# A change to a kernel

A Trainium2 kernel in Tile. Each change is traced through the code before it is run; then its result is given, and at the end why.

## The inputs

From the reference program:

~~~python
D_MODEL = 1024
BATCH = 1
SEQ = 2048
DEPTH = 2
N_A_LAYERS = DEPTH // 2
N_B_LAYERS = DEPTH - N_A_LAYERS
SSM_EXPAND = 2
D_INNER = SSM_EXPAND * D_MODEL
SSM_HEAD_DIM = 64
SSM_HEADS = D_INNER // SSM_HEAD_DIM
SSM_GROUPS = 4
SSM_HPG = SSM_HEADS // SSM_GROUPS
D_STATE = 128
CONV_WIDTH = 4
CONV_CH = D_INNER + 2 * SSM_GROUPS * D_STATE
SSM_IN = D_INNER + CONV_CH + SSM_HEADS
CHUNK = 128
ATT_HEADS = 16
KV_HEADS = 4
HEAD_DIM = 64
Q_PER_KV = ATT_HEADS // KV_HEADS
ATT_WIDTH = ATT_HEADS * HEAD_DIM
KV_WIDTH = KV_HEADS * HEAD_DIM
WINDOW = 128
BLOCK = WINDOW
ROPE_THETA = 10000.0
PLE_DIM = 256
EPS = 1e-6
kernel_name = 'yoco_ssd_swa_sink_hybrid'
_drawn_inputs = setup_inputs
def setup_inputs(seed: int = 0) -> dict:
    key = jax.random.key(seed)
    ks = jax.random.split(key, 24)
    f32 = jnp.float32
    def nrm(k, shape, scale):
        return jax.random.normal(k, shape, f32) * scale
    dt0 = jnp.exp(jax.random.uniform(ks[7], (N_A_LAYERS, SSM_HEADS), f32, np.log(1e-3), np.log(1e-1)))
    offs = jax.random.randint(ks[3], (BATCH, 1), 0, 1024, jnp.int32)
    return {
        'x': nrm(ks[0], (BATCH, SEQ, D_MODEL), 1.0),
        'p': nrm(ks[1], (DEPTH, BATCH, SEQ, PLE_DIM), 1.0),
        'positions': (offs + jnp.arange(SEQ, dtype=jnp.int32)[None, :]).astype(jnp.int32),
        'ssm_norm_w': 1.0 + nrm(ks[2], (N_A_LAYERS, D_MODEL), 0.05),
        'ssm_in_w': nrm(ks[4], (N_A_LAYERS, D_MODEL, SSM_IN), D_MODEL ** -0.5),
        'ssm_conv_w': nrm(ks[5], (N_A_LAYERS, CONV_WIDTH, CONV_CH), CONV_WIDTH ** -0.5),
        'ssm_conv_b': nrm(ks[6], (N_A_LAYERS, CONV_CH), 0.02),
        'ssm_dt_bias': dt0 + jnp.log(-jnp.expm1(-dt0)),
        'ssm_a_log': jnp.log(jax.random.uniform(ks[8], (N_A_LAYERS, SSM_HEADS), f32, 1.0, 16.0)),
        'ssm_d': 1.0 + nrm(ks[9], (N_A_LAYERS, SSM_HEADS), 0.1),
        'ssm_gnorm_w': 1.0 + nrm(ks[10], (N_A_LAYERS, D_INNER), 0.05),
        'ssm_out_w': nrm(ks[11], (N_A_LAYERS, D_INNER, D_MODEL), D_INNER ** -0.5),
        'kv_norm_w': 1.0 + nrm(ks[12], (D_MODEL,), 0.05),
        'kv_w': nrm(ks[13], (D_MODEL, 2 * KV_WIDTH), D_MODEL ** -0.5),
        'k_norm_w': 1.0 + nrm(ks[14], (HEAD_DIM,), 0.05),
        'attn_norm_w': 1.0 + nrm(ks[15], (N_B_LAYERS, D_MODEL), 0.05),
        'attn_in_w': nrm(ks[16], (N_B_LAYERS, D_MODEL, 2 * ATT_WIDTH), D_MODEL ** -0.5),
        'q_norm_w': 1.0 + nrm(ks[17], (N_B_LAYERS, HEAD_DIM), 0.05),
        'attn_sinks': nrm(ks[18], (N_B_LAYERS, ATT_HEADS), 0.5),
        'attn_out_w': nrm(ks[19], (N_B_LAYERS, ATT_WIDTH, D_MODEL), ATT_WIDTH ** -0.5),
        'ple_norm_w': 1.0 + nrm(ks[20], (DEPTH, D_MODEL), 0.05),
        'ple_gate_w': nrm(ks[21], (DEPTH, D_MODEL, D_MODEL), D_MODEL ** -0.5),
        'ple_proj_w': nrm(ks[22], (DEPTH, PLE_DIM, D_MODEL), 0.5 * PLE_DIM ** -0.5),
    }
def setup_inputs(seed=0):
    import zlib
    import numpy as np
    out = dict(_drawn_inputs(seed))
    spreads = {}
    factors = {'ssm_conv_b': 2.765,
     'kv_norm_w': 8.0,
     'k_norm_w': 8.0,
     'attn_norm_w': 8.0,
     'q_norm_w': 8.0,
     'attn_sinks': 200.0,
     'ple_norm_w': 8.0}
    for name, (base, spread) in spreads.items():
        noise = np.random.default_rng([zlib.crc32(name.encode()), seed]).standard_normal(out[name].shape)
        drawn = base * np.exp(spread * noise) if base else spread * noise
        out[name] = __import__('jax').numpy.asarray(drawn.astype(out[name].dtype))
    for name, factor in factors.items():
        out[name] = (out[name] * factor).astype(out[name].dtype)
    return out
~~~

## The kernel

This version passes the check below. Parts that the changes do not touch are left out, as marked.

~~~python
import math
from contextlib import ExitStack
import concourse.bass as bass
import concourse.tile as tile
from concourse import mybir
from concourse.masks import make_identity
from concourse._compat import with_exitstack
F32 = mybir.dt.float32
F32R = mybir.dt.float32r
I32 = mybir.dt.int32
AF = mybir.ActivationFunctionType
ALU = mybir.AluOpType
AX = mybir.AxisListType
PSUM = bass.MemoryType.PSUM
DRAM = bass.MemoryType.DRAM
EPS = 1e-6
NEG = -1.0e30
RSQRT_SEED = 1597463007.0
# ... lines 19 to 31 stand in the diff
    nc = tc.nc
    NB = xT.shape[0]
    T = 512
    NS = NB * 4
# ... lines 36 to 60 stand in the diff
        ti = t.bitcast(I32)
        nc.vector.tensor_scalar(ti, x.bitcast(I32), 1, None, op0=ALU.logical_shift_right)
        nc.vector.tensor_scalar(y.bitcast(I32), ti, -1.0, RSQRT_SEED, op0=ALU.mult, op1=ALU.add)
        for _ in range(3):
            nc.vector.scalar_tensor_tensor(t, y, -0.5, y, op0=ALU.mult, op1=ALU.mult)
# ... lines 66 to 73 stand in the diff
        nc.vector.tensor_scalar(x, rb[:, 0:4], 1.0 / n, EPS, op0=ALU.mult, op1=ALU.add)
        y = rsqrt_newton(pool, x, 4, "rms")
# ... lines 76 to 82 stand in the diff
    class Stream:
        def __init__(self, pool, stage, seq, ahead):
            self.pool, self.stage, self.seq, self.ahead = pool, stage, seq, ahead
            self.ready, self.at = [], 0
        def _load(self):
            i, scale, nk = self.seq[self.at]
            self.at += 1
            raw = self.stage.tile([128, 1024], F32, tag="ws", name=f"ws{self.at}")
            nc.sync.dma_start(raw, wts[i])
            w = self.pool.tile([128, 2, 1024], F32R, tag="w", name=f"w{self.at}")
            if scale is None:
                split(w[:, 0, :], w[:, 1, :], raw)
            else:
                m = 1024 // nk
                for k in range(nk):
                    sl = slice(k * m, k * m + m)
                    sc = scale[:, k : k + 1]
                    nc.scalar.activation(w[:, 0, sl], raw[:, sl], AF.Copy, scale=sc)
                    nc.vector.scalar_tensor_tensor(w[:, 1, sl], raw[:, sl], sc, w[:, 0, sl].bitcast(F32),
                                                   op0=ALU.mult, op1=ALU.subtract)
            self.ready.append(w)
        def get(self, i):
# ... lines 105 to 173 stand in the diff
            t = lambda n: one.tile([128, 128], F32, tag=n, name=n)
            e, s, s2, q = t("spe"), t("sps"), t("sp2"), t("spq")
            dt = one.tile([128, 128], F32, tag="dt", name=f"dt{b}", bufs=2)
# ... lines 177 to 182 left out
            nc.vector.tensor_tensor(s2, s, s, op=ALU.mult)
            nc.vector.tensor_scalar(q, s2, 1.0 / 15, None, op0=ALU.mult)
            for d in (13, 11, 9, 7, 5, 3):
# ... lines 186 to 192 stand in the diff
            nc.tensor.matmul(pm[:, 0:128], tri, dA, start=True, stop=True)
            nc.tensor.matmul(pm[:, 128:256], ones, dA, start=True, stop=True)
            nc.tensor.matmul(pm[:, 256:384], dA, tri, start=True, stop=True)
            ac = one.tile([128, 128], F32, tag="ac", name=f"ac{b}", bufs=2)
# ... lines 197 to 206 left out
            R = one.tile([32, 1024], F32R, tag="R", name=f"R{b}")
            for i in range(2):
                nc.gpsimd.dma_start(R[16 * i : 16 * i + 16].rearrange("q (r i) -> q r i", r=8), at[:, i])
            DT[b] = (dt, ac, wend, cdec, R)
# ... lines 211 to 224 stand in the diff
                ps = gemm()
                raw = tp.tile([128, T + 3], F32, tag="raw", name="raw")
                nc.gpsimd.tensor_copy(raw[:, 0:3], carry[:, ch])
                nc.scalar.copy(raw[:, 3 : T + 3], ps)
                nc.gpsimd.tensor_copy(carry[:, ch], raw[:, T : T + 3])
                acc = tp.tile([128, T], F32, tag="acc", name="acc")
                tap = lambda j: cw[:, 4 * ch + j : 4 * ch + j + 1]
                nc.scalar.activation(acc, ps, AF.Identity, scale=tap(3), bias=cw[:, 96 + ch : 97 + ch])
                for j in (2, 1, 0):
# ... lines 234 to 245 stand in the diff
            for t in (4, 5, 0, 1, 2, 3):
                steps.append(lambda t=t: conv(t))
            for t in range(4):
                steps.append(lambda t=t: zz(t))
            if g == 2 and b + 1 < NB:
                steps.insert(4, lambda: norm_in(b + 1))
            return steps
        def ssd_steps(n):
            b, g = divmod(n, 4)
            xbc, sz = X.pop(n)
            dt, ac, wend, cdec, R = DT[b]
            st8 = {}
            def prep(c):
                cs = slice(c * 128, c * 128 + 128)
# ... lines 260 to 269 stand in the diff
                nc.vector.tensor_tensor(xw, xt, wend[:, col].unsqueeze(2).broadcast_to((128, 8, 64)), op=ALU.mult)
                bt = sp.tile([128, 128], F32, tag="bt", name="bt")
                nc.scalar.copy(bt, bc[:, 0:128])
                cbm = sp.tile([128, 128], F32, tag="cbm", name="cbm")
# ... lines 274 to 276 left out
            def half(c, hf):
                cs = slice(c * 128, c * 128 + 128)
                xdt, xw, bt, cbm, y = st8[c]
                ab = pa.tile([128, 4, 128], F32, tag="abc", name="abc", bufs=2)
# ... lines 281 to 283 left out
                ea = sp.tile([128, 4, 128], F32, tag="ea", name="ea")
                nc.scalar.activation(ea, ab, AF.Exp)
                seg = sp.tile([128, 4, 128], F32, tag="seg", name="seg")
                for h in range(4):
# ... lines 288 to 294 stand in the diff
                        h = 4 * hf + 2 * t + r
                        o = y[64 * r : 64 * r + 64, 2 * hf + t, :]
# ... lines 297 to 301 left out
            def fin(c):
                cs = slice(c * 128, c * 128 + 128)
                col = slice(c * 32 + 8 * g, c * 32 + 8 * g + 8)
                xdt, xw, bt, cbm, y = st8.pop(c)
                st = pa.tile([128, 512], F32, tag="st", name="st")
                nc.tensor.matmul(st, bt, xw.rearrange("p a b -> p (a b)"), start=True, stop=True)
                pv = prev[:, g].rearrange("p (a b) -> p a b", a=8)
                nc.vector.tensor_tensor(pv, pv, cdec[:, col].unsqueeze(2).broadcast_to((128, 8, 64)), op=ALU.mult)
# ... lines 310 to 339 stand in the diff
                if ib >= len(B) or (ia < len(A) and ia * len(B) <= ib * len(A)):
                    A[ia]()
                    ia += 1
                else:
                    B[ib]()
# ... lines 345 to 355 stand in the diff
        pg = sb.enter_context(tc.tile_pool(name="pgb", bufs=3, space=PSUM))
        pa = sb.enter_context(tc.tile_pool(name="pab", bufs=1, space=PSUM))
        def t2k(name, dt=F32):
            return t2.tile([128, T], dt, tag="t2k", name=name)
        mask = bc.tile([128, 256], F32, name="mask")
        nc.gpsimd.memset(mask, 0.0)
        nc.gpsimd.affine_select(out=mask, in_=mask, pattern=[[1, 256]], compare_op=ALU.is_ge, fill=NEG, base=-1,
                                channel_multiplier=-1)
# ... lines 364 to 370 stand in the diff
        nc.vector.tensor_copy(posf, posi)
        csd = dram.tile([2, 128, NS, 32], F32, name="csd")
        cosr = t2k("cosr")[:, 0 : NS * 32].rearrange("p (s f) -> p s f", f=32)
        sinr = t2k("sinr")[:, 0 : NS * 32].rearrange("p (s f) -> p s f", f=32)
# ... lines 375 to 400 left out
        nc.sync.dma_start(csd[0], cosr)
        nc.sync.dma_start(csd[1], sinr)
# ... lines 403 to 467 stand in the diff
                t = 2 * i + j
                ps = pg.tile([128, T], F32, tag="g", name="o1")
                mm3(ps, w, K8[:4], Y1[b], slice(128 * j, 128 * j + 128))
                nc.vector.tensor_tensor(H[b][:, t], ps, H[b][:, t], op=ALU.add)
        class Sq:
            def __init__(self):
                self.acc = None
            def add(self, src):
                if self.acc is None:
                    self.acc = t2.tile([128, T], F32, tag="sqa", name="sqa", bufs=1)
                    nc.scalar.activation(self.acc, src, AF.Square)
                    return
# ... lines 480 to 504 stand in the diff
        def rope_pair(ps, r, cos, sin, s0):
            qn = t2k("qn")
            q4 = qn.rearrange("p (g d) -> p g d", d=64)
            nc.vector.tensor_tensor(q4, ps.rearrange("p s (h d) -> p (s h) d", d=64),
# ... lines 509 to 511 left out
            bcast = lambda x, n: x[:, s0 : s0 + 2].unsqueeze(2).broadcast_to((128, 2, 4, n))
# ... lines 513 to 518 left out
        def tok_unit(a):
            w2 = [ws.get(0) for _ in range(2)]
            res = []
            for sp_ in range(2):
                ps = pg.tile([128, 2, 256], F32, tag="g", name="tk")
                for s in range(2):
                    tok = slice((2 * sp_ + s) * 128, (2 * sp_ + s) * 128 + 128)
                    for k in range(8):
                        w = w2[k // 4].rearrange("p i (k m) -> p i k m", k=4)[:, :, k % 4]
                        for j, (x, y) in enumerate(((0, 0), (0, 1), (1, 0))):
                            nc.tensor.matmul(ps[:, s], a[k][:, x, tok], w[:, y], start=k == 0 and j == 0,
# ... lines 530 to 544 stand in the diff
            raw = bc.tile([128, 2, 4, 32], F32, tag="tabr", name=pre + "r")
            for i in range(2):
                nc.sync.dma_start(raw[:, i], csd[i, :, 4 * b : 4 * b + 4])
            cr, sr = raw[:, 0], raw[:, 1]
# ... lines 549 to 554 left out
        def attention(b, a, qts, oraw):
            par = a % 2
            ph = slice(64 * par, 64 * par + 64)
            for s in range(4):
                qT = qts[s]
                keys = slice(s * 128, s * 128 + 256)
                P = t4.tile([128, 4, 256], F32, tag="t4k", name="P")
                mx = sm.tile([128, 4], F32, tag="mx", name="mx")
                for hh in range(2):
                    sc = pa.tile([128, 2, 256], F32, tag="sc", name="sc", bufs=2)
# ... lines 565 to 571 left out
                sink = vc("sink", 4 * a, 4)
# ... lines 573 to 586 left out
                pv = pa.tile([128, T], F32, tag="pv", name="pv")
                for kh in range(2):
# ... lines 589 to 592 left out
                    nc.scalar.copy(ptS, pt.rearrange("p h q -> p (h q)"))
                    nc.tensor.matmul(pv[ph, :], VV[:, s + kh, 64 * a : 64 * a + 64], ptS, start=kh == 0, stop=kh == 1)
                nc.scalar.copy(oraw[ph, :, s * 128 : s * 128 + 128],
                               pv[ph, :].rearrange("p (h q) -> p h q", h=4))
# ... lines 597 to 633 stand in the diff
                nc.vector.memset(VV[:, 0], 0.0)
            else:
                nc.scalar.copy(KT[:, :, 0:128], KT[:, :, 512:640].bitcast(F32))
# ... lines 637 to 643 stand in the diff
                for j in range(2):
                    nc.scalar.copy(kd[:, :, j], kr)
                kl = t2k("kl", F32R)
# ... lines 647 to 654 left out
                pt = pa.tile([128, 2, 2, 128], F32R, tag="tr", name="klp", bufs=2)
                for s in range(2):
                    for pr in range(2):
                        nc.tensor.transpose(pt[:, pr, s], kl[:, s * 256 + pr * 128 : s * 256 + pr * 128 + 128], identr)
# ... lines 659 to 671 stand in the diff
                    qr = rope_pair(pss[i], r[:, 8 * i : 8 * i + 8], cq, sq, 2 * i)
                    qs = t4.tile([128, 8, 2, 64], F32R, tag="t4k", name="qs")
                    nc.scalar.copy(qs[:, :, hi], qr)
                    nc.vector.tensor_tensor(qs[:, :, lo], qr, qs[:, :, hi].bitcast(F32), op=ALU.subtract)
                    for s in range(2):
# ... lines 677 to 707 stand in the diff
    x = f("x")[0]
    S = x.shape[0]
    NB = S // 512
# ... lines 711 to 714 left out
    xT = chan(x)
    pT = np.stack([chan(p[0]), chan(p[1])])
    pos = np.ascontiguousarray(np.asarray(i["positions"])[0].reshape(S // 128, 128).T)
    def tiles(w, m):
        k, n = w.shape
        a = w.reshape(k // 128, 128, n // m, m).transpose(2, 1, 0, 3)
        nk = k // 128
# ... lines 722 to 725 left out
    cols = []
# ... lines 727 to 740 left out
    vec = np.zeros((128, NV), np.float32)
# ... lines 742 to 764 left out
def kernel(**inputs):
# ... lines 766 to 771 left out
    for n, a in arrays.items():
        feeds[f"in_{n}"] = a
        args.append(nc.dram_tensor(f"in_{n}", a.shape, mybir.dt.from_np(a.dtype), kind="ExternalInput").ap())
    nb = arrays["xT"].shape[0]
    args.append(nc.dram_tensor("out_h", (nb, 128, 8, 512), F32, kind="ExternalOutput").ap())
# ... lines 777 to 780 left out
~~~

## The check

Each version is built for the chip and then run in the instruction-level simulator with its race detector on. The run must end, and the outputs must be finite and agree with the reference within bounds. A version can fail by a data race, a semaphore race, a deadlock, NaN or inf, wrong values, a read of memory that it has not written, or a refusal by the build. The simulator fills memory that was never written with NaN and refuses most reads of bytes that still belong to an earlier tile. Tile gives a tile its slot at its first write; tiles of one tag take their slots in the order in which the code first writes them, while other ready work may be reordered; a deadlock over slots is found when the kernel is built.

## Change 1, to the kernel above

~~~diff
--- before.py
+++ after.py
@@ -19,13 +19,14 @@
 _V = {}
 _off = 0
 for _n, _w in (
-    ("convw", 96), ("convb", 24), ("ssmn", 8), ("plen", 16), ("kvn", 8), ("atn", 8), ("dsk", 16),
-    ("gnw", 16), ("dtb", 1), ("alog", 32), ("sink", 16), ("qnw", 64), ("knw", 64), ("invf", 32),
+    ("convw", 96), ("convb", 24), ("ssmn", 8), ("dsk", 16), ("gnw", 16), ("dtb", 1), ("alog", 32),
+    ("plen", 16), ("kvn", 8), ("atn", 8), ("sink", 16), ("qnw", 64), ("knw", 64), ("invf", 32),
 ):
     _V[_n] = (_off, _off + _w)
     _off += _w
 NV = _off
-WB = 2
+NVA = _V["plen"][0]
+NACT = 20
 W_IN, W_O1, W_O2, W_G0, W_P0, W_KV, W_Q, W_GT, W_AO, W_G1, W_P1, W_END = 0, 40, 48, 56, 64, 66, 70, 78, 86, 94, 102, 104
 @with_exitstack
 def trunk(ctx: ExitStack, tc: tile.TileContext, xT, pT, pos, wts, wdt, vec, out):
@@ -36,25 +37,18 @@
     cst = ctx.enter_context(tc.tile_pool(name="cst", bufs=1))
     dram = ctx.enter_context(tc.tile_pool(name="dram", bufs=1, space=DRAM))
     ydr = [dram.tile([128, 16, T], F32, tag=f"y{b}", name=f"ydr{b}") for b in range(NB)]
-    V = cst.tile([128, NV], F32, name="V")
-    nc.sync.dma_start(V, vec)
+    V = cst.tile([128, NV - NVA], F32, name="V")
+    nc.sync.dma_start(V, vec[:, NVA:])
+    VA = []
     def vc(name, i=0, n=1):
         o = _V[name][0] + i
-        return V[:, o : o + n]
+        return VA[0][:, o : o + n] if o < NVA else V[:, o - NVA : o - NVA + n]
     ident = cst.tile([128, 128], F32, name="ident")
     make_identity(nc, ident)
     identr = cst.tile([128, 128], F32R, name="identr")
     nc.vector.tensor_copy(identr, ident)
     ones = cst.tile([128, 128], F32, name="ones")
     nc.vector.memset(ones, 1.0)
-    tri = cst.tile([128, 128], F32, name="tri")
-    nc.gpsimd.memset(tri, 1.0)
-    nc.gpsimd.affine_select(out=tri, in_=tri, pattern=[[1, 128]], compare_op=ALU.is_ge, fill=0.0,
-                            base=0, channel_multiplier=-1)
-    cw = cst.tile([128, 120], F32, name="cw")
-    nc.vector.tensor_scalar(cw, V[:, _V["convw"][0] : _V["convb"][1]], 0.5, None, op0=ALU.mult)
-    gnw = cst.tile([128, 16], F32, name="gnw")
-    nc.vector.tensor_scalar(gnw, vc("gnw", 0, 16), 0.5, None, op0=ALU.mult)
     def rsqrt_newton(pool, x, n, tag):
         y = pool.tile([128, n], F32, tag=tag + "y", name=tag + "y")
         t = pool.tile([128, n], F32, tag=tag + "t", name=tag + "t")
@@ -66,8 +60,8 @@
             nc.vector.tensor_tensor(t, t, x, op=ALU.mult)
             nc.vector.scalar_tensor_tensor(y, t, 1.5, y, op0=ALU.add, op1=ALU.mult)
         return y
-    def rms_bcast(pool, psum, tag, acc, n):
-        rb = psum.tile([128, T], F32, tag=tag, name="rb")
+    def rms_bcast(pool, psum, tag, acc, n, want_y=False, **kw):
+        rb = psum.tile([128, T], F32, tag=tag, name="rb", **kw)
         for s in range(4):
             nc.tensor.matmul(rb[:, s : s + 1], acc[:, s * 128 : s * 128 + 128], ones[:, 0:1], start=True, stop=True)
         x = pool.tile([128, 4], F32, tag="rmsx", name="rmsx")
@@ -76,7 +70,7 @@
         for s in range(4):
             nc.tensor.matmul(rb[:, s * 128 : s * 128 + 128], y[:, s : s + 1].broadcast_to((128, 128)), ident,
                              start=True, stop=True)
-        return rb
+        return (rb, y) if want_y else rb
     def split(hi, lo, src):
         nc.scalar.activation(hi, src, AF.Copy)
         nc.vector.tensor_tensor(lo, src, hi.bitcast(F32), op=ALU.subtract)
@@ -105,69 +99,123 @@
             while self.at < len(self.seq) and len(self.ready) < 1 + self.ahead:
                 self._load()
             return self.ready.pop(0)
-    def mm3(ps, w, a, ks, first, last, mcol=128):
+    def wview(w, nk):
+        return w.rearrange("p i (k m) -> p i k m", k=nk)
+    def mm3(ps, w, ks, act, cols=slice(0, 128), first=True, last=True):
         n = len(ks)
         for j, (kw, ka) in enumerate(ks):
             for r, (p, q) in enumerate(((0, 0), (0, 1), (1, 0))):
-                nc.tensor.matmul(ps, w[p][:, kw, :], a[q][:, ka, :], start=first and j == 0 and r == 0,
+                nc.tensor.matmul(ps, w[:, p, kw, cols], act[ka][:, q], start=first and j == 0 and r == 0,
                                  stop=last and j == n - 1 and r == 2)
+    K8 = [(k, k) for k in range(8)]
+    wp = ctx.enter_context(tc.tile_pool(name="wp", bufs=3))
+    wst = ctx.enter_context(tc.tile_pool(name="wst", bufs=2))
+    hp = ctx.enter_context(tc.tile_pool(name="hp", bufs=2))
+    ap = ctx.enter_context(tc.tile_pool(name="ap", bufs=NACT))
+    def act_tiles(n, name, dt=F32R):
+        return [ap.tile([128, 2, T], dt, tag="act", name=f"{name}{k}") for k in range(n)]
+    def seq():
+        r = [(W_IN + i, None, 8) for b in range(NB) for i in range(40)]
+        r += [(W_O2 + t, None, 8) for t in range(8)]
+        kvn, atn = vc("kvn", 0, 8), vc("atn", 0, 8)
+        for b in range(NB):
+            nxt = [(W_O1 + i, None, 4) for i in range(4)] if b + 1 < NB else []
+            for t in range(8):
+                if t % 2 == 0:
+                    if b == 0:
+                        r.append((W_O1 + t // 2, None, 4))
+                    r.append((W_O1 + 4 + t // 2, None, 4))
+                if b > 0:
+                    r.append((W_O2 + t, None, 8))
+            for t in range(8):
+                if t % 4 == 0:
+                    r.append((W_P0 + t // 4, None, 2))
+                r.append((W_G0 + t, None, 8))
+            r += nxt[0:2]
+            r += [(W_KV + i, kvn[:, 4 * (i % 2) : 4 * (i % 2) + 4], 4) for i in range(4)]
+            for pr in range(2):
+                r += [(W_Q + 4 * pr + i, atn[:, 4 * (i % 2) : 4 * (i % 2) + 4], 4) for i in range(4)]
+                r += [(W_GT + 4 * pr + i, atn, 8) for i in range(4)]
+            r += nxt[2:4]
+            r += [(W_AO + i, None, 8) for i in range(8)]
+            for t in range(8):
+                if t % 4 == 0:
+                    r.append((W_P1 + t // 4, None, 2))
+                r.append((W_G1 + t, None, 8))
+        return r
+    ws = Stream(wp, wst, seq(), 2)
+    H = {}
+    Y1 = {}
+    def load_h(b):
+        h = hp.tile([128, 8, T], F32, tag="h", name=f"h{b}")
+        for k in range(0, 8, 4):
+            nc.sync.dma_start(h[:, k : k + 4], xT[b, :, k : k + 4])
+        H[b] = h
     with ExitStack() as sa:
-        wp = sa.enter_context(tc.tile_pool(name="wa", bufs=3))
-        wst = sa.enter_context(tc.tile_pool(name="wsa", bufs=2))
-        up = sa.enter_context(tc.tile_pool(name="ua", bufs=1))
-        xp = sa.enter_context(tc.tile_pool(name="xa", bufs=2))
         tp = sa.enter_context(tc.tile_pool(name="ta", bufs=2))
         sp = sa.enter_context(tc.tile_pool(name="sa", bufs=2))
         one = sa.enter_context(tc.tile_pool(name="oa", bufs=1))
         pg = sa.enter_context(tc.tile_pool(name="pga", bufs=2, space=PSUM))
         pa = sa.enter_context(tc.tile_pool(name="paa", bufs=1, space=PSUM))
+        VA.append(one.tile([128, NVA], F32, name="VA"))
+        nc.sync.dma_start(VA[0], vec[:, :NVA])
+        tri = one.tile([128, 128], F32, name="tri")
+        nc.gpsimd.memset(tri, 1.0)
+        nc.gpsimd.affine_select(out=tri, in_=tri, pattern=[[1, 128]], compare_op=ALU.is_ge, fill=0.0,
+                                base=0, channel_multiplier=-1)
+        cw = one.tile([128, 120], F32, name="cw")
+        nc.vector.tensor_scalar(cw, VA[0][:, _V["convw"][0] : _V["convb"][1]], 0.5, None, op0=ALU.mult)
+        gnw = one.tile([128, 16], F32, name="gnw")
+        nc.vector.tensor_scalar(gnw, vc("gnw", 0, 16), 0.5, None, op0=ALU.mult)
         aneg = one.tile([128, 32], F32, name="aneg")
         nc.scalar.activation(aneg, vc("alog", 0, 32), AF.Exp)
         nc.vector.tensor_scalar(aneg, aneg, -1.0, None, op0=ALU.mult)
         sel = one.tile([32, 16], F32R, name="sel")
         nc.vector.tensor_tensor(sel, ident[0:32, 0:16], ident[0:32, 16:32], op=ALU.add)
         dtw = one.tile([128, 2, 8, 32], F32R, name="dtw")
-        dtr = one.tile([128, 8, 32], F32, name="dtr")
+        dtr = wst.tile([128, 1024], F32, tag="ws", name="dtr")[:, 0:256].rearrange("p (k m) -> p k m", k=8)
         nc.sync.dma_start(dtr, wdt)
         split(dtw[:, 0], dtw[:, 1], dtr)
         carry = one.tile([128, 24, 3], F32, name="carry")
         nc.gpsimd.memset(carry, 0.0)
         prev = one.tile([128, 4, 512], F32, name="prev")
         nc.gpsimd.memset(prev, 0.0)
-        ws = Stream(wp, wst, [(W_IN + i, None, 8) for b in range(NB) for i in range(40)], 2)
         U = {}
         DT = {}
+        def load_split(views, src):
+            for k, a in enumerate(views):
+                raw = tp.tile([128, T], F32, tag="th", name="ld")
+                nc.sync.dma_start(raw, src[:, k])
+                split(a[:, 0], a[:, 1], raw)
+            return views
         XS = {}
         def norm_in(b):
-            x = up.tile([128, 8, T], F32, tag="x", name=f"x{b}")
+            x = hp.tile([128, 8, T], F32, tag="h", name=f"x{b}")
             for k in range(8):
                 nc.sync.dma_start(x[:, k], xT[b, :, k])
-            acc = None
+            acc = tp.tile([128, T], F32, tag="gacc", name="sqa")
             for k in range(8):
+                if k == 0:
+                    nc.scalar.activation(acc, x[:, k], AF.Square)
+                    continue
                 q = tp.tile([128, T], F32, tag="th", name="sq")
                 nc.scalar.activation(q, x[:, k], AF.Square)
-                if acc is None:
-                    acc = tp.tile([128, T], F32, tag="sqa", name="sqa", bufs=1)
-                    nc.gpsimd.tensor_copy(acc, q)
-                else:
-                    nc.gpsimd.tensor_tensor(acc, acc, q, op=ALU.add)
-            rb = rms_bcast(tp, pa, "xt", acc, 1024)
+                nc.gpsimd.tensor_tensor(acc, acc, q, op=ALU.add)
+            rb = rms_bcast(tp, pa, "abc", acc, 1024, bufs=2)
             for k in range(8):
                 nc.vector.scalar_tensor_tensor(x[:, k], x[:, k], vc("ssmn", k), rb, op0=ALU.mult, op1=ALU.mult)
             XS[b] = x
         def make_u(b):
-            u = up.tile([128, 2, 8, T], F32R, tag="u", name=f"u{b}")
-            x = XS.pop(b)
+            u, x = act_tiles(8, f"u{b}_"), XS.pop(b)
             for k in range(8):
-                split(u[:, 0, k], u[:, 1, k], x[:, k])
+                split(u[k][:, 0], u[k][:, 1], x[:, k])
             U[b] = u
         def dt_path(b):
-            make_u(b)
             u = U[b]
             ps = pg.tile([128, T], F32, tag="g", name="dtps")
-            mm3(ps[0:32, :], (dtw[:, 0], dtw[:, 1]), (u[:, 0], u[:, 1]), [(k, k) for k in range(8)], True, True)
-            dts = one.tile([32, T], F32, tag="dts", name="dts")
-            nc.scalar.activation(dts, ps[0:32, :], AF.Identity, bias=V[0:32, _V["dtb"][0] : _V["dtb"][1]])
+            mm3(ps[0:32, :], dtw, K8, u, slice(0, 32))
+            dts = tp.tile([128, T], F32, tag="th", name="dts")[0:32, :]
+            nc.scalar.activation(dts, ps[0:32, :], AF.Identity, bias=VA[0][0:32, _V["dtb"][0] : _V["dtb"][1]])
             pt = pa.tile([128, T], F32, tag="xt", name="dtt")
             for c in range(4):
                 nc.tensor.transpose(pt[:, c * 32 : c * 32 + 32], dts[:, c * 128 : c * 128 + 128], ident[0:32, 0:32])
@@ -186,7 +234,7 @@
                 nc.vector.scalar_tensor_tensor(q, q, 1.0 / d, s2, op0=ALU.add, op1=ALU.mult)
             nc.vector.scalar_tensor_tensor(q, q, 1.0, s, op0=ALU.add, op1=ALU.mult)
             nc.vector.scalar_tensor_tensor(dt, q, 2.0, dt, op0=ALU.mult, op1=ALU.add)
-            dA = t("dA")
+            dA = t("spe")
             nc.vector.tensor_tensor(dA.rearrange("p (c h) -> p c h", c=4), dt.rearrange("p (c h) -> p c h", c=4),
                                     aneg.unsqueeze(1).broadcast_to((128, 4, 32)), op=ALU.mult)
             pm = pa.tile([128, T], F32, tag="xt", name="dtm")
@@ -211,14 +259,14 @@
         X = {}
         def gemm_steps(n):
             b, g = divmod(n, 4)
-            xbc = xp.tile([128, 6, T], F32, tag="xbc", name=f"xbc{n}")
-            sz = xp.tile([128, 4, T], F32, tag="sz", name=f"sz{n}")
+            if g == 0:
+                make_u(b)
+            tl = act_tiles(5, f"x{n}_", F32)
+            xbc, sz = tl[0:3], tl[3:5]
             X[n] = (xbc, sz)
             def gemm():
-                w = ws.get(0)
                 ps = pg.tile([128, T], F32, tag="g", name="g")
-                wk = [w[:, i].rearrange("p (k m) -> p k m", k=8) for i in range(2)]
-                mm3(ps, wk, (U[b][:, 0], U[b][:, 1]), [(k, k) for k in range(8)], True, True)
+                mm3(ps, wview(ws.get(0), 8), K8, U[b])
                 return ps
             def conv(t):
                 ch = (4 * g + t) if t < 4 else (16 + g if t == 4 else 20 + g)
@@ -234,12 +282,12 @@
                     nc.vector.scalar_tensor_tensor(acc, raw[:, j : j + T], tap(j), acc, op0=ALU.mult, op1=ALU.add)
                 th = tp.tile([128, T], F32, tag="th", name="th")
                 nc.scalar.activation(th, acc, AF.Tanh)
-                nc.vector.scalar_tensor_tensor(xbc[:, t], th, 1.0, acc, op0=ALU.add, op1=ALU.mult)
+                nc.vector.scalar_tensor_tensor(xbc[t // 2][:, t % 2], th, 1.0, acc, op0=ALU.add, op1=ALU.mult)
             def zz(t):
                 ps = gemm()
                 th = tp.tile([128, T], F32, tag="th", name="th")
                 nc.scalar.activation(th, ps, AF.Tanh, scale=0.5)
-                nc.vector.scalar_tensor_tensor(sz[:, t], th, 1.0, ps, op0=ALU.add, op1=ALU.mult)
+                nc.vector.scalar_tensor_tensor(sz[t // 2][:, t % 2], th, 1.0, ps, op0=ALU.add, op1=ALU.mult)
             steps = []
             if g == 0:
                 steps.append(lambda: dt_path(b))
@@ -260,10 +308,10 @@
                 col = slice(c * 32 + 8 * g, c * 32 + 8 * g + 8)
                 xt = pa.tile([128, 8, 64], F32, tag="xt", name="xt")
                 for t in range(4):
-                    nc.tensor.transpose(xt[:, 2 * t : 2 * t + 2].rearrange("p a b -> p (a b)"), xbc[:, t, cs], ident)
+                    nc.tensor.transpose(xt[:, 2 * t : 2 * t + 2].rearrange("p a b -> p (a b)"), xbc[t // 2][:, t % 2, cs], ident)
                 bc = pa.tile([128, 256], F32, tag="bc", name="bc")
-                nc.tensor.transpose(bc[:, 0:128], xbc[:, 4, cs], ident)
-                nc.tensor.matmul(bc[:, 128:256], xbc[:, 4, cs], xbc[:, 5, cs], start=True, stop=True)
+                nc.tensor.transpose(bc[:, 0:128], xbc[2][:, 0, cs], ident)
+                nc.tensor.matmul(bc[:, 128:256], xbc[2][:, 0, cs], xbc[2][:, 1, cs], start=True, stop=True)
                 xdt = sp.tile([128, 8, 64], F32, tag="xdt", name="xdt")
                 nc.vector.tensor_tensor(xdt, xt, dt[:, col].unsqueeze(2).broadcast_to((128, 8, 64)), op=ALU.mult)
                 xw = sp.tile([128, 8, 64], F32, tag="xw", name="xw")
@@ -288,7 +336,7 @@
                     hc = c * 32 + 8 * g + 4 * hf + h
                     nc.scalar.activation(seg[:, h], ab[:, h], AF.Relu, scale=-1.0, bias=ac[:, hc : hc + 1])
                 nc.scalar.activation(seg, seg, AF.Exp, scale=-1.0)
-                nc.vector.tensor_tensor(ea, ea, xbc[:, 5, cs].unsqueeze(1).broadcast_to((128, 4, 128)), op=ALU.mult)
+                nc.vector.tensor_tensor(ea, ea, xbc[2][:, 1, cs].unsqueeze(1).broadcast_to((128, 4, 128)), op=ALU.mult)
                 nc.vector.tensor_tensor(seg, seg, cbm.unsqueeze(1).broadcast_to((128, 4, 128)), op=ALU.mult)
                 for t in range(2):
                     for r in range(2):
@@ -310,30 +358,41 @@
                 nc.vector.tensor_tensor(prev[:, g], st, prev[:, g], op=ALU.add)
                 yt = sp.tile([128, 4, 128], F32, tag="yt", name="yt", bufs=1)
                 for t in range(4):
-                    nc.vector.scalar_tensor_tensor(yt[:, t], xbc[:, t, cs], vc("dsk", 4 * g + t), y[:, t],
+                    nc.vector.scalar_tensor_tensor(yt[:, t], xbc[t // 2][:, t % 2, cs], vc("dsk", 4 * g + t), y[:, t],
                                                    op0=ALU.mult, op1=ALU.add)
-                nc.vector.tensor_tensor(sz[:, :, cs], yt, sz[:, :, cs], op=ALU.mult)
                 q = sp.tile([128, 4, 128], F32, tag="q", name="q", bufs=1)
-                nc.scalar.activation(q, sz[:, :, cs], AF.Square)
+                for t in range(2):
+                    nc.vector.tensor_tensor(sz[t][:, :, cs], yt[:, 2 * t : 2 * t + 2], sz[t][:, :, cs], op=ALU.mult)
+                    nc.scalar.activation(q[:, 2 * t : 2 * t + 2], sz[t][:, :, cs], AF.Square)
                 nc.gpsimd.tensor_tensor(q[:, 0:2], q[:, 0:2], q[:, 2:4], op=ALU.add)
                 if c == 0:
-                    st8["acc"] = sp.tile([128, T], F32, tag="gacc", name="gacc")
+                    st8["acc"] = tp.tile([128, T], F32, tag="gacc", name="gacc")
                 nc.gpsimd.tensor_tensor(st8["acc"][:, cs], q[:, 0], q[:, 1], op=ALU.add)
             def gn():
-                rb = rms_bcast(tp, pa, "xt", st8["acc"], 2048)
+                rb = rms_bcast(tp, pa, "abc", st8["acc"], 2048, bufs=2)
                 for t in range(4):
-                    nc.vector.scalar_tensor_tensor(sz[:, t], sz[:, t], gnw[:, 4 * g + t : 4 * g + t + 1], rb,
+                    v = sz[t // 2][:, t % 2]
+                    nc.vector.scalar_tensor_tensor(v, v, gnw[:, 4 * g + t : 4 * g + t + 1], rb,
                                                    op0=ALU.mult, op1=ALU.mult)
-                nc.sync.dma_start(ydr[b][:, 4 * g : 4 * g + 4, :], sz)
+                    if t % 2:
+                        nc.sync.dma_start(ydr[b][:, 4 * g + t - 1 : 4 * g + t + 1, :], sz[t // 2])
             steps = []
             for c in range(4):
                 steps += [lambda c=c: prep(c), lambda c=c: half(c, 0), lambda c=c: half(c, 1), lambda c=c: fin(c)]
             steps.append(gn)
             return steps
+        def tail_steps():
+            load_h(0)
+            h, y2 = H[0], act_tiles(8, "y2_")
+            def step(t):
+                ps = pg.tile([128, T], F32, tag="g", name="o")
+                mm3(ps, wview(ws.get(0), 8), K8, y2)
+                nc.vector.tensor_tensor(h[:, t], ps, h[:, t], op=ALU.add)
+            return [lambda: load_split(y2, ydr[0][:, 8:16, :])] + [lambda t=t: step(t) for t in range(8)]
         norm_in(0)
         NU = NB * 4
         for n in range(NU + 1):
-            A = gemm_steps(n) if n < NU else []
+            A = gemm_steps(n) if n < NU else tail_steps()
             B = ssd_steps(n - 1) if n > 0 else []
             ia = ib = 0
             while ia < len(A) or ib < len(B):
@@ -345,11 +404,7 @@
                     ib += 1
     with ExitStack() as sb:
         bc = sb.enter_context(tc.tile_pool(name="cb", bufs=1))
-        wp = sb.enter_context(tc.tile_pool(name="wb", bufs=3))
-        wst = sb.enter_context(tc.tile_pool(name="wsb", bufs=WB))
-        hp = sb.enter_context(tc.tile_pool(name="hb", bufs=2))
-        ap = sb.enter_context(tc.tile_pool(name="ab", bufs=12))
-        op = sb.enter_context(tc.tile_pool(name="ob", bufs=1))
+        yp = sb.enter_context(tc.tile_pool(name="yp", bufs=1))
         t2 = sb.enter_context(tc.tile_pool(name="t2", bufs=5))
         t4 = sb.enter_context(tc.tile_pool(name="t4", bufs=2))
         sm = sb.enter_context(tc.tile_pool(name="sm", bufs=2))
@@ -364,7 +419,7 @@
         nc.gpsimd.affine_select(out=mask, in_=mask, pattern=[[-1, 256]], compare_op=ALU.is_ge, fill=NEG, base=128,
                                 channel_multiplier=1)
         nqk = bc.tile([128, 128], F32, name="nqk")
-        nc.vector.tensor_scalar(nqk, V[:, _V["qnw"][0] : _V["knw"][1]], -1.0, None, op0=ALU.mult)
+        nc.vector.tensor_scalar(nqk, vc("qnw", 0, 128), -1.0, None, op0=ALU.mult)
         posi = bc.tile([128, NS], I32, name="posi")
         nc.sync.dma_start(posi, pos)
         posf = bc.tile([128, NS], F32, name="posf")
@@ -403,65 +458,16 @@
         KT = bc.tile([128, 4, 640], F32R, name="KT")
         KL = bc.tile([128, 2, 640], F32R, name="KL")
         VV = bc.tile([128, 5, 256], F32, name="VV")
-        def seq():
-            r = [(W_O1 + i, None, 4) for i in range(4)]
-            kvn, atn = vc("kvn", 0, 8), vc("atn", 0, 8)
-            for b in range(NB):
-                nxt = [(W_O1 + i, None, 4) for i in range(4)] if b + 1 < NB else []
-                for t in range(8):
-                    if t % 2 == 0:
-                        r.append((W_O1 + 4 + t // 2, None, 4))
-                    r.append((W_O2 + t, None, 8))
-                r += nxt[0:1]
-                for t in range(8):
-                    if t % 4 == 0:
-                        r.append((W_P0 + t // 4, None, 2))
-                    r.append((W_G0 + t, None, 8))
-                r += nxt[1:2]
-                r += [(W_KV + i, kvn[:, 4 * (i % 2) : 4 * (i % 2) + 4], 4) for i in range(4)]
-                for pr in range(2):
-                    r += [(W_Q + 4 * pr + i, atn[:, 4 * (i % 2) : 4 * (i % 2) + 4], 4) for i in range(4)]
-                    r += [(W_GT + 4 * pr + i, atn, 8) for i in range(4)]
-                r += nxt[2:3]
-                r += [(W_AO + i, None, 8) for i in range(8)]
-                r += nxt[3:4]
-                for t in range(8):
-                    if t % 4 == 0:
-                        r.append((W_P1 + t // 4, None, 2))
-                    r.append((W_G1 + t, None, 8))
-            return r
-        ws = Stream(wp, wst, seq(), 2)
-        H = {}
-        Y1 = {}
         def load_split(views, src):
             for k, a in enumerate(views):
                 raw = t2k("raw")
                 nc.sync.dma_start(raw, src[:, k])
                 split(a[:, 0], a[:, 1], raw)
             return views
-        def act_tiles(n, name):
-            return [ap.tile([128, 2, T], F32R, tag="act", name=f"{name}{k}") for k in range(n)]
-        def big_tile(name):
-            o = op.tile([128, 2, 8, T], F32R, tag="o", name=name)
-            return o, [o[:, :, k] for k in range(8)]
-        def wview(w, nk):
-            return w.rearrange("p i (k m) -> p i k m", k=nk)
-        def mm3(ps, w, ks, act, cols=slice(0, 128), first=True, last=True):
-            n = len(ks)
-            for j, (kw, ka) in enumerate(ks):
-                for r, (p, q) in enumerate(((0, 0), (0, 1), (1, 0))):
-                    nc.tensor.matmul(ps, w[:, p, kw, cols], act[ka][:, q], start=first and j == 0 and r == 0,
-                                     stop=last and j == n - 1 and r == 2)
-        K8 = [(k, k) for k in range(8)]
         def gemm(a):
             ps = pg.tile([128, T], F32, tag="g", name="g")
             mm3(ps, wview(ws.get(0), 8), K8, a)
             return ps
-        def start_block(b):
-            h = hp.tile([128, 8, T], F32, tag="h", name=f"h{b}")
-            for k in range(0, 8, 4):
-                nc.sync.dma_start(h[:, k : k + 4], xT[b, :, k : k + 4])
-            H[b], Y1[b] = h, load_split(act_tiles(4, "y1_"), ydr[b][:, 0:4, :])
         def out1(b, i):
             w = wview(ws.get(0), 4)
             for j in range(2):
@@ -480,25 +486,35 @@
                 q = t2k("sq")
                 nc.scalar.activation(q, src, AF.Square)
                 nc.gpsimd.tensor_tensor(self.acc, self.acc, q, op=ALU.add)
-        def ple(b, layer, fill, sqn, emit):
+        def feed(t, src, u, sq, w=None):
+            if w is None:
+                split(u[t][:, 0], u[t][:, 1], src)
+            else:
+                nc.scalar.activation(u[t][:, 0], src, AF.Copy, scale=w)
+                nc.vector.scalar_tensor_tensor(u[t][:, 1], src, w, u[t][:, 0].bitcast(F32),
+                                               op0=ALU.mult, op1=ALU.subtract)
+            sq.add(src)
+        def rms(sq):
+            rb, y = rms_bcast(sm, pa, "pv", sq.acc, 1024, want_y=True)
+            rs = t2.tile([128, T], F32, tag="rbs", name="rbs", bufs=1)
+            nc.scalar.copy(rs, rb)
+            return rs, y
+        def load_p(b, layer):
+            return load_split([t4.tile([128, 2, T], F32R, tag="t4k", name=f"p{k}") for k in range(2)], pT[layer, b])
+        def ple(b, u, p, sq, emit):
             h = H[b]
-            rb = rms_bcast(sm, pa, "pv", sqn.acc, 1024)
-            u = act_tiles(8, "u")
-            for k in range(8):
-                raw = t2k("un")
-                nc.vector.scalar_tensor_tensor(raw, h[:, k], vc("plen", 8 * layer + k), rb,
-                                               op0=ALU.mult, op1=ALU.mult)
-                split(u[k][:, 0], u[k][:, 1], raw)
-            p = load_split([t4.tile([128, 2, T], F32R, tag="t4k", name=f"p{k}") for k in range(2)], pT[layer, b])
-            fill()
+            rs = None
             for t in range(8):
                 if t % 4 == 0:
                     pw = wview(ws.get(0), 2)
-                pp = pg.tile([128, T], F32, tag="g", name="pp")
+                pp = pa.tile([128, T], F32, tag="sc", name="pp", bufs=2)
                 mm3(pp, pw, K8[:2], p, slice(128 * (t % 4), 128 * (t % 4) + 128))
                 g = gemm(u)
+                if rs is None:
+                    rs, _ = rms(sq)
                 th = t2k("th")
-                nc.scalar.activation(th, g, AF.Tanh, scale=0.5)
+                nc.vector.tensor_tensor(th, g, rs, op=ALU.mult)
+                nc.scalar.activation(th, th, AF.Tanh, scale=0.5)
                 nc.vector.scalar_tensor_tensor(th, th, 1.0, pp, op0=ALU.add, op1=ALU.mult)
                 nc.vector.scalar_tensor_tensor(h[:, t], th, 0.5, h[:, t], op0=ALU.mult, op1=ALU.add)
                 emit(t)
@@ -530,15 +546,20 @@
                                              stop=k == 7 and j == 2)
                 res.append(ps)
             return res
-        def head_rms(pss):
+        def head_rms(pss, y, y2):
             ssq = sm.tile([128, 16], F32, tag="ssq", name="ssq")
             for i, ps in enumerate(pss):
                 q = t2k("hsq")
                 nc.scalar.activation(q, ps.rearrange("p s d -> p (s d)"), AF.Square)
                 nc.vector.tensor_reduce(ssq[:, 8 * i : 8 * i + 8], q.rearrange("p (g d) -> p g d", d=64), axis=AX.X,
                                         op=ALU.add)
+            v = lambda x: x.rearrange("p (s h) -> p s h", s=4)
+            bcast = lambda x: x.unsqueeze(2).broadcast_to((128, 4, 4))
+            nc.vector.tensor_tensor(v(ssq), v(ssq), bcast(y2), op=ALU.mult)
             nc.vector.tensor_scalar(ssq, ssq, 1.0 / 64, EPS, op0=ALU.mult, op1=ALU.add)
-            return rsqrt_newton(sm, ssq, 16, "hr")
+            r = rsqrt_newton(sm, ssq, 16, "hr")
+            nc.vector.tensor_tensor(v(r), v(r), bcast(y), op=ALU.mult)
+            return r
         def tables(b, w, nw, pre):
             cos = bc.tile([128, 4, 64], F32, tag="tabc", name=pre + "c")
             sin = bc.tile([128, 4, 64], F32, tag="tabs", name=pre + "s")
@@ -597,37 +618,44 @@
         mask0 = t2k("mask0")[:, 0:256]
         nc.gpsimd.affine_select(out=mask0, in_=mask, pattern=[[1, 256]], compare_op=ALU.is_ge, fill=NEG, base=-128,
                                 channel_multiplier=0)
-        start_block(0)
-        for i in range(4):
-            out1(0, i)
+        def y_tiles(name):
+            return act_tiles(4, name)
         for b in range(NB):
             h = H[b]
-            q2 = load_split(act_tiles(4, "q2_"), ydr[b][:, 4:8, :])
-            y2 = load_split(big_tile("y2")[1], ydr[b][:, 8:16, :])
-            sqn = Sq()
+            if b == 0:
+                y1 = load_split(act_tiles(4, "y1_"), ydr[b][:, 0:4, :])
+            else:
+                y2 = load_split(act_tiles(8, "y2_"), ydr[b][:, 8:16, :])
+            q2 = load_split(y_tiles("q2_"), ydr[b][:, 4:8, :])
+            p = load_p(b, 0)
+            sqn, u2 = Sq(), act_tiles(8, "u2_")
             for t in range(8):
                 if t % 2 == 0:
+                    w1 = wview(ws.get(0), 4) if b == 0 else None
                     wq = wview(ws.get(0), 4)
+                cols = slice(128 * (t % 2), 128 * (t % 2) + 128)
                 ps = pg.tile([128, T], F32, tag="g", name="o2")
-                mm3(ps, wq, K8[:4], q2, slice(128 * (t % 2), 128 * (t % 2) + 128), last=False)
-                mm3(ps, wview(ws.get(0), 8), K8, y2, first=False)
+                mm3(ps, wq, K8[:4], q2, cols, last=False)
+                if b == 0:
+                    mm3(ps, w1, K8[:4], y1, cols, first=False)
+                else:
+                    mm3(ps, wview(ws.get(0), 8), K8, y2, first=False)
                 nc.vector.tensor_tensor(h[:, t], ps, h[:, t], op=ALU.add)
-                sqn.add(h[:, t])
-            if b + 1 < NB:
-                start_block(b + 1)
+                feed(t, h[:, t], u2, sqn, vc("plen", t))
             def fill(i):
                 if b + 1 < NB:
                     out1(b + 1, i)
-            sq3 = Sq()
-            ple(b, 0, lambda: fill(0), sqn, lambda t: sq3.add(h[:, t]))
-            rb = rms_bcast(sm, pa, "pv", sq3.acc, 1024)
-            u3 = act_tiles(8, "u3_")
-            for k in range(8):
-                raw = t2k("un")
-                nc.vector.tensor_tensor(raw, h[:, k], rb, op=ALU.mult)
-                split(u3[k][:, 0], u3[k][:, 1], raw)
+            sq3, u3 = Sq(), act_tiles(8, "u3_")
+            ple(b, u2, p, sqn, lambda t: feed(t, h[:, t], u3, sq3))
+            if b + 1 < NB:
+                load_h(b + 1)
+                Y1[b + 1] = load_split(y_tiles("y1_"), ydr[b + 1][:, 0:4, :])
+            fill(0)
+            fill(1)
+            rs, yr = rms(sq3)
+            yr2 = sm.tile([128, 4], F32, tag="yr2", name="yr2")
+            nc.vector.tensor_tensor(yr2, yr, yr, op=ALU.mult)
             ck, sk = tables(b, vc("knw", 0, 64), nqk[:, 64:128], "k")
-            fill(1)
             if b == 0:
                 nc.scalar.activation(KT[:, :, 0:128], ones.unsqueeze(1).broadcast_to((128, 4, 128)), AF.Copy, scale=0.0)
                 nc.scalar.activation(KL[:, :, 0:128], ones.unsqueeze(1).broadcast_to((128, 2, 128)), AF.Copy, scale=0.0)
@@ -637,7 +665,7 @@
                 nc.scalar.copy(KL[:, :, 0:128], KL[:, :, 512:640].bitcast(F32))
                 nc.scalar.copy(VV[:, 0], VV[:, 4])
             pss = tok_unit(u3)
-            r = head_rms(pss)
+            r = head_rms(pss, yr, yr2)
             for i in range(2):
                 kr = rope_pair(pss[i], r[:, 8 * i : 8 * i + 8], ck, sk, 2 * i)
                 kd = t4.tile([128, 8, 2, 64], F32R, tag="t4k", name="kd")
@@ -659,13 +687,13 @@
                 c0 = (1 + 2 * i) * 128
                 nc.scalar.copy(KL[:, :, c0 : c0 + 256], pt.rearrange("p r s t -> p r (s t)").bitcast(F32))
             pss = tok_unit(u3)
-            for i in range(2):
-                nc.scalar.copy(VV[:, 1 + 2 * i : 3 + 2 * i], pss[i])
+            for s in range(4):
+                nc.scalar.activation(VV[:, 1 + s], pss[s // 2][:, s % 2], AF.Copy, scale=yr[:, s : s + 1])
             cq, sq = tables(b, vc("qnw", 0, 64), nqk[:, 0:64], "q")
-            ot, o = big_tile("o")
+            o = act_tiles(8, "o")
             def qunit(a):
                 pss = tok_unit(u3)
-                r = head_rms(pss)
+                r = head_rms(pss, yr, yr2)
                 qts = []
                 hi, lo = (0, 1) if a % 2 == 0 else (1, 0)
                 for i in range(2):
@@ -677,31 +705,33 @@
                         pt = pa.tile([128, 4, 128], F32R, tag="tr", name="qtp", bufs=2)
                         for h_ in range(4):
                             nc.tensor.transpose(pt[:, h_], qs[:, 4 * s + h_].rearrange("p j d -> p (j d)"), identr)
-                        qT = t2.tile([128, 4, 128], F32R, tag="qT", name="qT", bufs=3)
+                        qT = t2.tile([128, 4, 128], F32R, tag="qT", name="qT", bufs=2)
                         nc.scalar.copy(qT, pt.bitcast(F32))
                         qts.append(qT)
                 return qts
             for pr in range(2):
-                oraw = op.tile([128, 4, T], F32, tag="oraw", name="oraw")
+                oraw = yp.tile([128, 4, T], F32, tag="oraw", name="oraw")
                 for a in (2 * pr, 2 * pr + 1):
                     qts = qunit(a)
                     attention(b, a, qts, oraw)
                 for r in range(4):
                     g = gemm(u3)
+                    tg = t2k("tg")
+                    nc.vector.tensor_tensor(tg, g, rs, op=ALU.mult)
                     th = t2k("th")
-                    nc.scalar.activation(th, g, AF.Tanh, scale=0.5)
-                    nc.vector.scalar_tensor_tensor(th, th, 1.0, g, op0=ALU.add, op1=ALU.mult)
+                    nc.scalar.activation(th, tg, AF.Tanh, scale=0.5)
+                    nc.vector.scalar_tensor_tensor(th, th, 1.0, tg, op0=ALU.add, op1=ALU.mult)
                     nc.vector.scalar_tensor_tensor(th, th, 0.5, oraw[:, r], op0=ALU.mult, op1=ALU.mult)
                     split(o[4 * pr + r][:, 0], o[4 * pr + r][:, 1], th)
+            p = load_p(b, 1)
             fill(2)
-            sq4 = Sq()
+            fill(3)
+            sq4, u4 = Sq(), act_tiles(8, "u4_")
             for t in range(8):
                 ps = gemm(o)
                 nc.vector.tensor_tensor(h[:, t], ps, h[:, t], op=ALU.add)
-                sq4.add(h[:, t])
-            def emit(t):
-                nc.sync.dma_start(out[b, :, t], h[:, t])
-            ple(b, 1, lambda: fill(3), sq4, emit)
+                feed(t, h[:, t], u4, sq4, vc("plen", 8 + t))
+            ple(b, u4, p, sq4, lambda t: nc.sync.dma_start(out[b, :, t], h[:, t]))
 def prepare(i):
     import numpy as np
     f = lambda n: np.asarray(i[n], np.float32) if np.asarray(i[n]).dtype != np.float32 else np.asarray(i[n])
~~~

### Trace

1. Hunks in order.
 - `_V` is reordered: VA columns 0 to 193, V 208 columns. `NACT = 20`.
 - `V` holds `vec[:, NVA:]`. `tri`, `cw`, `gnw` move to pool `one`.
 - `rms_bcast` gains `want_y` and `**kw`.
 - `mm3`, `wview`, `seq`, `Stream` and the pools `wp`, `wst`, `hp`, `ap` move to the outer scope. Tag "act" gets 20 slots of 4096 B.
 - Phase A: u is 8 act tiles, each xbc/sz group is 5. `dtr`, `dts`, `dA`, `sqa`, `gacc` share tags. rb moves to PSUM tag "abc". `tail_steps` is new.
 - Phase B: `feed`, `rms`, `load_p`; late normalisation in `ple`, `head_rms`, V and gates. pp moves to tag "sc". qT goes from 3 to 2 buffers. o, y2, u2, u3, u4 are all act tiles.

2. `vc`. `seq()` runs before `VA` is filled. It asks only for `kvn` and `atn`, whose offsets are at least `NVA`, so it reads V. `ssmn`, `alog`, `gnw`, `dsk` are asked after `VA.append(...)`. In phase B the names are `plen`, `kvn`, `atn`, `sink`, `qnw`, `knw`, `invf`, all in V. `vc("qnw", 0, 128)` spans the adjacent qnw and knw. Closed. The packing of `vec` is left out.

3. Weight order.
 - A pops 40 per block, then 8 `W_O2` in `tail_steps`; `seq` lists those.
 - B, b=0: per even t, `w1` then `wq`; `seq` appends `W_O1 + t // 2`, then `W_O1 + 4 + t // 2`.
 - b>0: `wq`, then one `W_O2` per t; same.
 - `ple` takes pw, then 8 gates with pw again at t=4; same. `fill(0)`, `fill(1)` match `nxt[0:2]`; `fill(2)`, `fill(3)` come before `W_AO` and match `nxt[2:4]`.

 The order closes.

4. Weight slots, 3. At b=0, t=0, `get` yields a with b and c loaded; the next `get` yields b and asks for d, with a, b, c all held. Does that lock? The matmuls of t=0 and t=1 read only a and b and do not depend on d. Other ready work may go ahead of d's first write; a and b then free. Holding pw for four trips leaves two slots to rotate. Closed.

5. Act slots in A.
 - n=0: u0 8 + x0 5 = 13. n=1: 18. n=2: x2 needs x0's slots, whose last access is `gn` of unit 0, emitted during n=1.
 - n=4: u0's last gemm is in n=3, so u1 8, x3 5 and x4 5 make 18.
 - n=16: y2 8 + x15 5, with u3 of A dead.

 No first write waits on a release that itself needs it.

6. Act slots in B.
 - b=0: y1 4, q2 4, u2 8 = 16.
 - In `ple`, u2 + u3 = 16 after y1 and q2 die. `Y1[1]` is first written later; the count is at most 20.
 - Attention: u3 8 + Y1 4 + o 8 = 20, exactly full.
 - u4 is first written after `fill(3)` and after the last `gemm(u3)`: o 8 + u4 8 = 16.
 - b=1: y2 8 + q2 4 + u2 8 = 20, after u4 ends in `ple`.

 The maximum equals `NACT`, so it fits. In `hp`, x of A dies in `make_u` before `load_h(0)` needs its slot; in B, h[b] and h[b+1] are the two.

7. qT with 2 slots. `qunit` makes four qT before `attention` reads any. qT2's copy waits for qT0, while pt2 and pt3 occupy both "tr" banks. Can attention s=0 still release qT0? By the printed structure its scores go to `tag="sc"`, separate from "tr", and P can take the "t4k" slot of the first qs once pt0 and pt1 are transposed. qT0's score reads need no "tr" bank, so qT0 frees, qT2 is copied, pt2 frees, and the transposes of P proceed. s=1 scores then free qT1 for qT3. With 3 buffers the fourth copy already waited on later code in the same way. The score lines are left out, so this stays a small risk.

8. Single-slot tags.
 - "sqa": sq3's first write is in `emit(0)`, after `rms(sq)` has read sqn's acc in the same trip; sq4 follows sq3's `rms`.
 - "rbs": ple 0's rs ends at t=7, then sq3's rs lasts through the gates, then ple 1's.
 - "rmsy" has 2: yr's last use, in `head_rms`, comes before ple 1's rms.
 - "t4k" has 2: p of layer 0 ends before kd; p of layer 1 is loaded after both attention pairs.
 - "gacc" has 2: norm's acc and one ssd acc.
 - `dA = t("spe")`: the printed lines after it use q, s, dt but not e. Lines 177 to 182 and 197 to 206 are left out.

 Closed on the printed lines.

9. PSUM. B: g 3, sc 2, pv 1, tr 2 = 8 banks; pp `[128, 512]` fp32 is 2 KiB, one bank. A keeps its tags; rb fits one "abc" bank. The scratch columns of rb are read before `rb` is rewritten, an order Tile keeps. Each group still starts with `start=True` in its own tile, as the Trainium skill's PSUM page asks of a group's first matmul.

10. Arithmetic.
 - `u = h * plen` without the rms factor; the gate is multiplied by rs per token before Tanh. The factor is constant over channels, so it commutes.
 - sq is taken from h before `ple` alters it, and u is already stored.
 - `head_rms`: ssq·y², scaled plus EPS, rsqrt, then times y: the head norm of y·raw. Column 8i + 4s + h maps to `p (s h)` with s in 0..3, and y has 4 token columns.
 - V is scaled by `yr[:, s]` per token partition. The gate uses tg in both the tanh and the product.
 - b=0 residual: the tail adds W_O2·y2, then q2 and y1. For b>0 y1 comes through `out1`.

 Agrees.

11. Space; the SBUF page gives about 208 KiB usable.
 - Shared: act 81920 + wp 24576 + wst 8192 + hp 32768 + cst about 2368 = 149824.
 - A: tp 16640 (raw, acc, th, gacc two each, small ones).
 - A: sp xdt, xw, ea, seg 16384, bt and cbm 2048, yt and q 4096 = 22528, with y taken as PSUM, since `o = y[...]` looks like a matmul output.
 - A: `one` about 20768 printed (prev 8192, R 4096, dtw 2048, four temporaries 2048, dt and ac 2048, the rest 2336).
 - Sum 209760, leaving about 3,100 for wend, cdec and at, which are left out. Two buffers for the first two is 2048, and at perhaps 1024: 212832. Tight, but inside.
 - B: 149824 + t2 18432 + t4 8192 + yp 8192 + bc about 25216 = 209856, plus sm under 2 KiB. It fits.

12. Operands and writers. `sz[t][:, :, cs]`, `yt[:, 2*t:2*t+2]` and q agree at `[128, 2, 128]`. `dtr` is 256 columns of a "ws" tile, written by its DMA before `split`. `dts` uses partitions 0 to 31 with the bias from `VA[0][0:32]`. y2's source `ydr[0][:, 8:16]` is written by `gn` of n=2 and 3, a DRAM tile Tile tracks. GpSimd touches only SBUF in the changed lines.

13. Weighing. No certain fault follows. The remaining risks are the SBUF total in A, resting on left-out tiles, and the qT slots with "tr". The riskiest new access is the 20-slot act rotation; `fill(3)` before u4's first write closes it. The forecast is a pass.

Verdict before the run: it passes the check (chance of passing: 75 in 100).

### Result

The version passed the check.

## Why change 1 passed

A near version deadlocked:

~~~text
DeadlockException: Deadlock detected!
Tile raw_2390 (needed by I-2391, InstTensorCopy from kernel.py::270) is waiting for a slot of tag 'raw' (without tag= or offset=, a tile's tag is its name) of pool 'ta' (bufs=2); all of that tag's slots are held by raw_2232, raw_2311.
Tile h0_11848 (needed by I-11849, InstDMACopy from kernel.py::152) is waiting for a slot of tag 'h' of pool 'hp' (bufs=2); all of that tag's slots are held by x2_4710, x3_7719.
[cut]
~~~

From that version to this one:

~~~diff
--- before.py
+++ after.py
@@ -189,4 +189,5 @@
                 split(a[:, 0], a[:, 1], raw)
             return views
+        XS = {}
         def norm_in(b):
             x = hp.tile([128, 8, T], F32, tag="h", name=f"x{b}")
@@ -202,7 +203,9 @@
                 nc.gpsimd.tensor_tensor(acc, acc, q, op=ALU.add)
             rb = rms_bcast(tp, pa, "abc", acc, 1024, bufs=2)
-            u = act_tiles(8, f"u{b}_")
             for k in range(8):
                 nc.vector.scalar_tensor_tensor(x[:, k], x[:, k], vc("ssmn", k), rb, op0=ALU.mult, op1=ALU.mult)
+            XS[b] = x
+        def make_u(b):
+            u, x = act_tiles(8, f"u{b}_"), XS.pop(b)
             for k in range(8):
                 split(u[k][:, 0], u[k][:, 1], x[:, k])
@@ -257,4 +260,6 @@
         def gemm_steps(n):
             b, g = divmod(n, 4)
+            if g == 0:
+                make_u(b)
             tl = act_tiles(5, f"x{n}_", F32)
             xbc, sz = tl[0:3], tl[3:5]
~~~

The easiest place to break is tag "act" with `NACT = 20` slots, at the hand-over from u0 to u1. The near version's `norm_in` created and first wrote u1's 8 tiles. `steps.insert(4, lambda: norm_in(b + 1))` puts that in n=2, while u0 is read by every gemm through n=3.

Even with x1 released, u0 8, u1 8 and x2 5 make 21. Tiles of a tag are first written in code order, so x2's remaining tiles and all of x3 stand behind u1. The near run's message fits: convolution `raw` tiles cannot get a slot, likely because earlier steps that must write act tiles cannot finish and keep the PSUM and `ta` slots that the convolutions need; `raw` itself is read only into `raw`'s carry and `acc`. `h0` waiting behind `x2` and `x3` in `hp` is likely only a consequence. The printed part does not name tag "act".

Here `norm_in` leaves the normalised block in its `hp` tile, `XS[b] = x`. `if g == 0: make_u(b)` puts u1's first write in n=4, after every n=3 gemm in code order. u0 can then retire without anything behind u1, and u1 8, x3 5, x4 5 make 18. One of the two `hp` slots holds the early x.

The deciding rule, first writes of one tag in code order, comes from the stated check; the slot count comes from the code.

On a chip. No chip run of this version is shown, and a pass in the simulator leaves that open.

The trace in hindsight. Step 5 decided it: "u0's last gemm is in n=3, so u1 8, x3 5 and x4 5 make 18" is right. It never asked why u1's first write stands in n=4 and not beside `norm_in` in n=2, where 21 tiles would be needed. Step 13 credits `fill(3)` before u4, a phase B matter, rather than `make_u(b)`.

Step 1: "VA columns 0 to 193" is false; the 193 columns are 0 to 192. It also has "`Stream`" move outward; that class stood outside already, and its instance `ws` moves.

Step 11 rested on unprinted tiles and an assumed PSUM y. Steps 7 and 8 also touched left-out lines. Step 8's "the printed lines after it use q, s, dt but not e" is wrong on q and s: the printed lines after `dA = t("spe")` use neither, only dt, and e is indeed absent. Step 9's "in its own tile" is also false: the groups of `rb`, of `pm` and of each `tok_unit` tile share one tile, each in its own columns or rewriting columns already read, which is harmless because each group ends before the next begins. The result settles the space, qT and "spe" doubts.

To carry over. When double-buffered activations move into one shared tag, find the step that first writes the next block's tiles and add up, at that step, every tile whose release needs code that first writes later tiles of that tag.
